# A change to a kernel

A Trainium2 kernel in raw Bass. Each change is traced through the code before it is run; then its result is given, and at the end why.

## The inputs

From the reference program:

~~~python
D_MODEL = 1024
BATCH = 1
SEQ = 512
DEPTH = 2
DEC_BATCH = 1
DEC_SEQ = 64
PAST_LEN = 128
CHUNK = 64
N_PAR_LAYERS = (DEPTH + 1) // 2
N_GM_LAYERS = DEPTH // 2
POOL_WINDOWS = (2, 4, 8, 16)
POOL_GROUPS = 4
POOL_GROUP_DIM = D_MODEL // 8
POOL_WIDTH = POOL_GROUPS * POOL_GROUP_DIM
POOL_STATE = max(POOL_WINDOWS) - 1
N_HEADS = 8
HEAD_DIM = D_MODEL // 16
N_KV_HEADS = 4
Q_PER_KV = N_HEADS // N_KV_HEADS
ATT_WIDTH = N_HEADS * HEAD_DIM
N_IDX_HEADS = 8
IDX_DIM = 64
TOPK_MAX = 256
Q_BLOCK = 128
ROPE_THETA = 500000.0
MIX_WIDTH = POOL_WIDTH + ATT_WIDTH
GM_CHUNK = 128
GM_HALF = D_MODEL
GM_GROUPS = 8
GM_GROUP_DIM = GM_HALF // GM_GROUPS
N_EXPERT_GROUPS = 4
EXPERTS_PER_GROUP = 8
N_EXPERTS = N_EXPERT_GROUPS * EXPERTS_PER_GROUP
TOPK_IN_GROUP = 2
D_EXPERT = D_MODEL // 4
MOE_BLOCK = 128
RMS_EPS = 1e-6
LN_EPS = 1e-5
kernel_name = "hybrid_pool_dsa_gmlp_hmoe_stream_step"
~~~

The reference program's inputs, by name, type and shape:

~~~text
x_prompt: float32 [1, 512, 1024]
x_sample: float32 [1, 64, 1024]
cache_k: float32 [1, 1, 128, 4, 64]
cache_v: float32 [1, 1, 128, 4, 64]
cache_idx_k: float32 [1, 1, 128, 64]
state_pool: float32 [1, 1, 15, 512]
norm_mix: float32 [2, 1024]
norm_ffn: float32 [2, 1024]
norm_final: float32 [1024]
par_w_in: float32 [1, 1024, 2120]
par_pool_w: float32 [1, 4, 128, 128]
par_pool_scale: float32 [1, 512]
par_w_out: float32 [1, 1024, 1024]
gm_w_in: float32 [1, 1024, 2048]
gm_ln_g: float32 [1, 1024]
gm_ln_b: float32 [1, 1024]
gm_ws: float32 [1, 8, 128, 128]
gm_bs: float32 [1, 8, 128]
gm_w_out: float32 [1, 1024, 1024]
moe_router_group: float32 [2, 1024, 4]
moe_router_expert: float32 [2, 1024, 32]
moe_w_gate: float32 [2, 32, 1024, 256]
moe_w_up: float32 [2, 32, 1024, 256]
moe_w_down: float32 [2, 32, 256, 1024]
~~~

## The kernel

This version passes the check below. Parts that the changes do not touch are left out, as marked.

~~~python
from contextlib import ExitStack
import numpy as np
import concourse.bass as bass
from concourse import mybir
F32 = mybir.dt.float32
F32R = mybir.dt.float32r
BF16 = mybir.dt.bfloat16
I32 = mybir.dt.int32
U32 = mybir.dt.uint32
ALU = mybir.AluOpType
ACT = mybir.ActivationFunctionType
AX = mybir.AxisListType
P = 128
D = 1024
C = D // P
TP, TS = 512, 64
T = TP + TS
PAST = 128
ROWS = [P] * (TP // P) + [TS]
T0 = [P * j for j in range(len(ROWS))]
NT = len(ROWS)
PW_ = 512
NG = 4
HIST = 15
NH, NKV, HD = 8, 4, 64
NIH = 8
QKV = 1608
QC = QKV // 4
OQ, OK_, OV, OQI, OKI, OWI = 0, 512, 768, 1024, 1536, 1600
NE, EG, NGRP = 32, 8, 4
FE = 256
BLK = 64
# ... lines 33 to 39 stand in the diff
NEG_SEL = -3.4e38
NEG = -1.0e30
LINE = HIST + TP + HIST + TS
XP0, XS0 = HIST, HIST + TP + HIST
HALF = T // 2
SCALE = HD ** -0.5
CON = {}
# ... lines 47 to 53 left out
def constants():
    con = np.zeros((P, NCON), np.float32)
    def put(name, a):
        lo, hi = CON[name]
# ... lines 58 to 81 left out
def build(nc, a, out):
    es = ExitStack()
    with es:
        sb = lambda name, shape, dt=F32: es.enter_context(nc.sbuf_tensor(name, shape, dt))
        sem = lambda name: es.enter_context(nc.semaphore(name))
        ps = [es.enter_context(nc.psum_tensor(f"bank{i}", [P, 512], F32)) for i in range(8)]
# ... lines 88 to 93 left out
        hT = sb("hT", [P, C, T])
        ring_at = place()
        ring = sb("ring", [P, 24576])
        mid = sb("mid", [P, 7168])
        dw_at = place()
        dw = sb("dw", [P, 2, C, 512])
# ... lines 100 to 103 left out
        pscale = sb("pscale", [P, NG])
# ... lines 105 to 107 left out
        cell = sb("cell", [1, 6])
        tab = sb("tab", [P, NPB, 2], I32)
        m8 = sb("m8", [P, 8])
        gates = sb("gates", [P, NT, 2])
        gix = sb("gix", [P, 2, 2], I32)
        six = sb("six", [P, 2, 2], I32)
        ovf = sb("ovf", [P, NOV + 2], I32)
        def c_(name, n=None):
            lo, hi = CON[name]
# ... lines 117 to 128 left out
        pool_out = rl.rearrange("p a n -> p (a n)").rearrange("p (a n) -> p a n", a=2)
        sm = cut(ring, 1024).rearrange("p (a n) -> p a n", a=2)
        pr = cut(ring, 1024).rearrange("p (a n) -> p a n", a=2)
        pT = cut(ring, 1024).rearrange("p (a n) -> p a n", a=2)
        kdc = pT.rearrange("p a n -> p (a n)")[:, 0:640].rearrange("p (a n) -> p a n", a=5)
        kd = cut(ring, 1024).rearrange("p (b a n) -> p b a n", b=2, a=4)
        at[0] = 8192
        R = cut(ring, NT * QKV).rearrange("p (j n) -> p j n", j=NT)
# ... lines 137 to 141 left out
        kic = cut(ring, 64)
# ... lines 143 to 148 left out
        wsr = ring[:, 20480:21504].rearrange("p (g n) -> p g n", g=8)
# ... lines 150 to 154 left out
        ckr = mid[:, 2048:2304]
        dT = mid[:, 0:4 * T].rearrange("p (g t) -> p g t", g=NG)
        line = mid[:, 2304:2304 + NG * LINE].rearrange("p (g t) -> p g t", g=NG)
# ... lines 158 to 211 left out
        s_con, s_small, s_xl = sem("con_loaded"), sem("small_loaded"), [sem(f"x_loaded{j}") for j in range(NT)]
        s_cache, s_gain, s_wr = sem("cache_loaded"), sem("gain_loaded"), sem("router_loaded")
        s_dw, s_dwf = [sem(f"dense_loaded{b}") for b in range(2)], sem("dense_used")
        s_pwl, s_gml = sem("pool_w_loaded"), sem("gmlp_small_loaded")
        s_ssq, s_h, s_tp, s_ht = sem("squares"), sem("rows_normed"), sem("rows_turned"), sem("hT_written")
# ... lines 217 to 220 left out
        s_res = sem("residual_added")
        s_pps, s_pev = sem("proj_done"), sem("proj_copied")
        s_dup, s_rope, s_tt, s_te = sem("keys_doubled"), sem("roped"), sem("heads_turned"), sem("heads_copied")
        s_is, s_ie, s_ia, s_mb = sem("index_scores"), sem("index_relu"), sem("index_added"), sem("mask_made")
        s_m0, s_pz = sem("mask0_made"), sem("line_zeroed")
        s_s, s_sm, s_nm, s_ex = sem("scores"), sem("scores_masked"), sem("neg_max"), sem("exp_done")
        s_pr, s_ptp, s_pte = sem("probs"), sem("probs_turned"), sem("probsT_copied")
        s_pv, s_oe = sem("pv_done"), sem("heads_out")
        s_pc, s_dt, s_yp, s_ype = sem("pool_chain"), sem("pool_diff"), sem("pool_y"), sem("pool_y_copied")
        s_pot, s_poe = sem("pool_state_turned"), sem("pool_state_copied")
# ... lines 231 to 237 left out
        s_wst, s_wsm, s_gps, s_gev = sem("ws_turned"), sem("ws_masked"), sem("gm_in_done"), sem("gelu_done")
# ... lines 239 to 243 left out
        s_xg = [[sem(f"gathered{l}{b}") for b in range(2)] for l in L2]
        s_sc = [[sem(f"scattered{l}{b}") for b in range(2)] for l in L2]
# ... lines 246 to 250 left out
        s_cry, o_cry = ([sem(f"{n}{l}") for l in L2] for n in ("carried", "ov_carried"))
        o_wgu, o_wd, o_xg, o_t, o_te, o_gu = ([sem(f"ov_{n}{l}") for l in L2] for n in
                                              ("gate_up_loaded", "down_loaded", "gathered", "turned", "xT", "gate_up"))
# ... lines 254 to 269 stand in the diff
        @block.sync
        def _(sp):
            def dense(q):
                if q >= 2:
                    sp.wait_ge(s_dwf, q - 1)
                if q < 4:
                    lo = PW_ + order(q)
                    src = a["par_w_in"][0, :, lo:lo + QC].rearrange("(p c) n -> p c n", c=C)
                elif q == 4:
                    src = a["par_w_in"][0, :, 0:PW_].rearrange("(p c) n -> p c n", c=C)
                elif q < 7:
                    src = a["par_w_out"][0, :, (q - 5) * 512:(q - 4) * 512].rearrange("(c p) n -> p c n", c=C)
                elif q < 11:
                    lo = [1024, 1536, 0, 512][q - 7]
                    src = a["gm_w_in"][0, :, lo:lo + 512].rearrange("(p c) n -> p c n", c=C)
                else:
                    src = a["gm_w_out"][0, :, (q - 11) * 512:(q - 10) * 512].rearrange("(p c) n -> p c n", c=C)
                sp.dma_start(dw[:, q % 2, :, 0:src.shape[2]], src).then_inc(s_dw[q % 2], 16)
            def load_gain(n):
                src = [a["norm_mix"][0], a["norm_ffn"][0], a["norm_mix"][1], a["norm_ffn"][1], a["norm_final"]][n]
                if n:
                    sp.wait_ge(s_h, NT * n)
                sp.dma_start(gain[:, :], src.partition_broadcast(P)).then_inc(s_gain, 16)
            def load_router(l):
                if l:
                    sp.wait_ge(s_lg, 1)
                sp.dma_start(wr[:, :, 0:4], a["moe_router_group"][l].rearrange("(p c) n -> p c n", c=C)).then_inc(s_wr, 16)
                sp.dma_start(wr[:, :, 4:36], a["moe_router_expert"][l].rearrange("(p c) n -> p c n", c=C)).then_inc(s_wr, 16)
            def gate_ups(l, e0, dst, signal, ks=(0, 1)):
                for k in ks:
                    for lo, w in ((0, "moe_w_gate"), (FE, "moe_w_up")):
                        sp.dma_start(dst[:, k, :, lo:lo + FE], a[w][l, bass.ds(e0 + k, 1)]
                                     .rearrange("e (p c) n -> p (e c) n", c=C)).then_inc(signal, 16)
            def downs(l, e0, dst, signal):
                for k in range(2):
                    sp.dma_start(dst[:, k], a["moe_w_down"][l, bass.ds(e0 + k, 1)]
                                 .rearrange("e (p c) n -> p (e c) n", c=2)).then_inc(signal, 16)
            def store_rows(n, l):
                for j in range(NT):
                    sp.wait_ge(s_h, NT * n + j + 1)
                    sp.dma_start(h_rows[l][T0[j]:T0[j] + ROWS[j], :], row(n, j)[0:ROWS[j], :]).then_inc(s_hst[j % 2], 16)
            def experts(l):
# ... lines 312 to 334 left out
                with sp.If(npairs > 0):
                    with sp.Fori(0, npairs) as m:
                        sp.wait_ge(o_d[l], m + 1)
                        es_ = [sp.value_load(ovf[0:1, bass.ds(2 * m + k, 1)], min_val=0, max_val=NE - 1) for k in range(2)]
                        for k, e in enumerate(es_):
                            for lo, w in ((0, "moe_w_gate"), (FE, "moe_w_up")):
                                sp.dma_start(wgu[1][:, k, :, lo:lo + FE], a[w][l, bass.ds(e, 1)]
                                             .rearrange("e (p c) n -> p (e c) n", c=C)).then_inc(o_wgu[l], 16)
# ... lines 343 to 350 left out
            def combine(l):
                sp.wait_ge(s_moe[l], 1)
                for j in range(NT):
# ... lines 354 to 369 stand in the diff
            load_router(0)
            sp.wait_ge(s_ssq, NT)
            sp.dma_start(pw[:, :, :], a["par_pool_w"][0].rearrange("g c d -> c g d")).then_inc(s_pwl, 16)
            load_gain(1)
            for q in range(2, 7):
                dense(q)
            sp.wait_ge(s_rope, 2 * NT)
            for o, lo, w in ((2, OK_, 256), (3, OV, 256), (4, OKI, 64)):
                dst = out[o][0, 0] if o == 4 else out[o][0, 0].rearrange("t h d -> t (h d)")
                sp.dma_start(dst.rearrange("(j p) n -> p j n", p=P), R[:, 0:4, lo:lo + w]).then_inc(s_kvo, 16)
                dst = out[o + 4][0, 0] if o == 4 else out[o + 4][0, 0].rearrange("t h d -> t (h d)")
                sp.dma_start(dst, R[0:TS, 4, lo:lo + w]).then_inc(s_kvo, 16)
            sp.wait_ge(s_poe, 1)
            for k in range(2):
                sp.dma_start(out[5 + 4 * k][0, 0], pool_out[0:HIST, k, :]).then_inc(s_poo, 16)
            sp.wait_ge(s_kvo, 16 * 6)
            sp.wait_ge(s_poo, 16 * 2)
            sp.wait_ge(s_pv, NU)
# ... lines 388 to 396 left out
            for b in range(2):
                sp.dma_start(*((lng, a["gm_ln_g"][0].partition_broadcast(P)) if b else
                               (lnb, a["gm_ln_b"][0].partition_broadcast(P)))).then_inc(s_gml, 16)
            sp.dma_start(wsr, a["gm_ws"][0].rearrange("g t s -> t g s")).then_inc(s_gml, 16)
# ... lines 401 to 403 left out
            sp.wait_ge(s_res, 15)
# ... lines 405 to 407 left out
            sp.dma_start(out[10][0, 0], v[0:TS, 4, :]).then_inc(s_gvo, 16)
# ... lines 409 to 430 left out
        def _(pool):
# ... lines 432 to 439 left out
            pool.memset(line[:, :, 0:HIST], 0.0).then_inc(s_pz, 1)
            link(pool.memset(index[:, 0, 0:P], 0.0))
            pool.memset(index[0:64, 0, 64:P], NEG).then_inc(s_m0, 1)
            pool.wait_ge(s_pev, NPROJ)
            pool.wait_ge(s_pz, 1)
            pool.wait_ge(s_te, 1)
            for g in range(NG):
# ... lines 447 to 453 left out
                pool.tensor_tensor(dst[:, XP0:XP0 + 16], src[:, XP0:XP0 + 16], c_("rcnt", NG)[:, g, :], ALU.mult)
                link(pool.tensor_scalar(dst[:, XP0 + 16:LINE], src[:, XP0 + 16:LINE], 1.0 / w, None, ALU.mult))
                pool.tensor_tensor(dT[:, g, 0:TP], dst[:, XP0:XP0 + TP], line[:, g, XP0:XP0 + TP], ALU.subtract)
                link(pool.tensor_tensor(dT[:, g, TP:T], dst[:, XS0:LINE], line[:, g, XS0:LINE], ALU.subtract))
                pool.nop().then_inc(s_dt, 1)
            def carry(signal, to, before):
                pool.wait_ge(signal, before)
                pool.tensor_tensor(cell[:, to:to + 1], cell[:, 4:5], cell[:, 5:6], ALU.add).then_inc(signal, 1)
# ... lines 462 to 473 stand in the diff
                take_index(six[:, b, :], l, i, n)
                pool.indirect_dma_start(y_rows[l], bass.IndirectOffsetOnAxis(ap=six[:, b, 1:2], axis=0), yb[:, b, :], None,
                                        bounds_check=2 * T - 1, oob_is_err=False).then_inc(s_sc[l][b], 16)
            def weights_low(q):
                for k in range(2):
                    pool.wait_ge(s_hi, 2 * (q - 7) + k + 1)
                    part = dw[:, q % 2, 4 * k:4 * k + 4, :]
# ... lines 481 to 486 left out
            for l in range(2):
# ... lines 488 to 491 left out
                gather(l, 0, 0, 0)
                gather(l, 1, 1, 1)
                def step(i, b):
                    gather(l, i + 2, b, 2 * i + 2, i + 1)
                    scatter(l, i, b, 2 * i + 3)
# ... lines 497 to 525 stand in the diff
                    for j in range(NT):
                        hT_low(j, s_ht, 2 * NT)
                    for q in range(8, 12):
# ... lines 529 to 533 left out
        def _(act):
            def copy(dst, src):
                return act.activation(dst, src, ACT.Copy)
            def split(q):
                act.wait_ge(s_dw[q % 2], 16 * (q // 2 + 1))
                if q in (8, 9):
                    act.wait_ge(s_res, 15)
                elif q > 9:
                    act.wait_ge(s_dwf, q - 1)
                for k in range(2):
                    copy(high[q - 7][:, 4 * k:4 * k + 4, :], dw[:, q % 2, 4 * k:4 * k + 4, :]).then_inc(s_hi, 1)
            def turned(j, parts):
# ... lines 546 to 550 left out
            def norm(n):
                def square(j):
                    if n == 0:
                        act.wait_ge(s_xl[j], 16)
                    else:
                        act.wait_ge(s_res, [0, 10, 15, 25, 30][n] - NT + j + 1)
                    act.activation(junk[0:ROWS[j], :], x[0:ROWS[j], j, :], ACT.Square, scale=D ** -0.5,
                                   accum_out=st[0:ROWS[j], j:j + 1]).then_inc(s_ssq, 1)
                    act.wait_ge(s_ssq, NT * n + j + 1)
                    act.activation(st[0:ROWS[j], 5 + j:6 + j], st[0:ROWS[j], j:j + 1], ACT.Sqrt, bias=eps[0:ROWS[j], 0:1]).then_inc(s_rs, 1)
                def hT_copy(j):
                    act.wait_ge(s_tp, NT * n + j + 1)
                    turned(j, n == 2).then_inc(s_ht, 1)
                square(0)
                for j in range(NT):
                    if j + 1 < NT:
                        square(j + 1)
                    if n < 4:
                        hT_copy(j)
            act.wait_ge(s_eps, 2)
            norm(0)
            for task in tasks:
                if task[0] == "proj":
# ... lines 574 to 580 stand in the diff
                    act.wait_ge(s_pps, n + 1)
                    acc = ps[4 + n % 4]
                    if m % 2 == 0:
                        copy(line[:, g, XP0:XP0 + HALF], acc[:, 0:HALF]).then_inc(s_pev, 1)
                    else:
                        copy(line[:, g, XP0 + HALF:XP0 + TP], acc[:, 0:TP - HALF])
                        copy(line[:, g, XS0:LINE], acc[:, TP - HALF:HALF]).then_inc(s_pev, 1)
                elif task[0] == "turn":
# ... lines 589 to 592 left out
                    if i == 0:
                        copy(kiTs[:, 0:PAST], b0[:, 0, :])
                        copy(line[:, :, XS0 - HIST:XS0], ps[0][:, 128:192].rearrange("p (g n) -> p g n", g=4)[:, :, 0:HIST])
                        copy(kTs[:, :, 0:PAST], b1).then_inc(s_te, 1)
                    elif i < 6:
# ... lines 598 to 600 left out
                        copy(dst, b1[:, 0, 0:ROWS[j]]).then_inc(s_te, 1)
                    else:
# ... lines 603 to 605 left out
                        copy(dst, b1[:, :, 0:ROWS[j]]).then_inc(s_te, 1)
# ... lines 607 to 614 left out
            def exp(u):
# ... lines 616 to 620 left out
                act.activation(pr[0:r, u % 2, 0:n], sm[0:r, u % 2, 0:n], ACT.Exp, bias=st[0:r, 10 + u % 2:11 + u % 2],
                               scale=SCALE, accum_out=st[0:r, 12 + u % 2:13 + u % 2]).then_inc(s_ex, 1)
            def probsT(u):
                b = u // NH
                act.wait_ge(s_ptp, u + 1)
                if u >= 2:
                    act.wait_ge(s_pv, u - 1)
                src, dst = (z.rearrange("p (c n) -> p c n", c=4) for z in (ps[u % 2][:, :], pT[:, u % 2, :]))
                if b < 4:
                    copy(dst[:, 0:b + 1, :], src[:, 0:b + 1, :]).then_inc(s_pte, 1)
                else:
                    copy(dst[:, 0, 0:TS], src[:, 0, 0:TS])
                    copy(dst[0:TS, 1, 0:TS], src[0:TS, 1, 0:TS]).then_inc(s_pte, 1)
            def heads(k):
# ... lines 635 to 640 stand in the diff
                    exp(u + 1)
# ... lines 642 to 658 stand in the diff
                act.activation(gsm[:, :, 1:2], gdf[:, :, 0:1], ACT.Exp).then_inc(s_ge, 1)
                def turned(i, b, first=False):
                    act.wait_ge(s_xt, i + 1 + PAIRS * l)
                    if not first:
                        act.wait_ge(s_gud, i - 1 + PAIRS * l)
                    for k in range(2):
                        ins = copy(xT[:, b, 4 * k:4 * k + 4, :], ps[k][:, :].rearrange("p (c t) -> p c t", c=4))
                    ins.then_inc(s_xte, 1)
                def rest(i, b, g, first=False, last=False):
# ... lines 668 to 674 left out
                    if not first:
                        act.wait_ge(s_sc[l][b], 16 * g)
                    copy(yb[:, b, 512:1024], ps[7][:, :]).then_inc(s_yea, 1)
# ... lines 678 to 686 left out
                npairs = act.value_load(ovf[0:1, NOV + 1:NOV + 2], min_val=0, max_val=NOV // 2)
                with act.If(npairs > 0):
                    with act.Fori(0, npairs) as m:
                        act.wait_ge(o_t[l], m + 1)
                        for k in range(2):
                            ins = copy(xT[:, 0, 4 * k:4 * k + 4, :], ps[k][:, :].rearrange("p (c t) -> p c t", c=4))
                        ins.then_inc(o_te[l], 1)
# ... lines 694 to 699 stand in the diff
            norm(1)
            experts(0)
            split(7)
            norm(2)
# ... lines 704 to 722 left out
            def gated(j):
                act.wait_ge(s_gt, j + 1)
                turned(j, True).then_inc(s_gte, 1)
# ... lines 726 to 741 left out
        def _(dve):
# ... lines 743 to 753 left out
            def norm(n, first=None):
                if first:
                    first(0)
                dve.wait_ge(s_gain, 16 * (n + 1))
                for j in range(NT):
                    r = ROWS[j]
                    if first and j + 1 < NT:
                        first(j + 1)
                    dve.wait_ge(s_rs, NT * n + j + 1)
                    inverse_root(r, st[0:r, j:j + 1], st[0:r, 5 + j:6 + j], 1e-6, st[0:r, 14 + j:15 + j])
                    if j >= 2 and n in (0, 2):
                        dve.wait_ge(s_tp, NT * n + j - 1)
                    dve.scalar_tensor_tensor(row(n, j)[0:r, :], x[0:r, j, :], st[0:r, 14 + j:15 + j], gain[0:r, :],
                                             ALU.mult, ALU.mult).then_inc(s_h, 1)
            def rope(j, lo, nh, dup, dst_n):
# ... lines 769 to 779 left out
                link(dve.tensor_tensor(x2, t[2], t[3], ALU.add))
                if j >= 2:
                    dve.wait_ge(s_tt, dst_n - 1)
                dve.tensor_copy(dup[0], dup[1]).then_inc(s_rope, 1)
# ... lines 784 to 796 stand in the diff
                                       R[0:ROWS[j], j, OKI:OKI + HD].unsqueeze(1).to_broadcast([ROWS[j], 2, HD])), j + 1)
            def index_add(b):
                r, n = ROWS[b], nkeys(b)
                acc = index[0:r, b, 0:n]
                for h in range(NIH):
                    u = IDX_TILES.index(b) * NIH + h
                    dve.wait_ge(s_ie, u + 1)
                    wi = R[0:r, b, OWI + h:OWI + h + 1]
                    if h == 0:
                        dve.tensor_scalar(acc, rl[0:r, u % 2, 0:n], wi, None, ALU.mult).then_inc(s_ia, 1)
                    else:
                        dve.scalar_tensor_tensor(acc, rl[0:r, u % 2, 0:n], wi, acc, ALU.mult, ALU.add).then_inc(s_ia, 1)
                    dve.wait_ge(s_ia, u + 1)
            def top_k(b):
                r, n = ROWS[b], nkeys(b)
                acc = index[0:r, b, 0:n]
# ... lines 813 to 817 left out
                dve.tensor_scalar(acc, acc, 0.5 * (NEG_SEL + NEG_ADM), NEG, ALU.is_gt, ALU.mult).then_inc(s_mb, 1)
# ... lines 819 to 821 left out
            for j in range(NT):
                dve.wait_ge(s_pev, 3 * NT + j + 1)
# ... lines 824 to 829 left out
            def masked(u):
# ... lines 831 to 839 left out
                dve.tensor_tensor_reduce(sm[0:r, u % 2, 0:n], ps[2 + u % 2][0:r, 0:n], index[0:r, b, 0:n], 1.0, -3.0e38,
                                         ALU.add, ALU.max, st[0:r, 20 + u % 2:21 + u % 2]).then_inc(s_sm, 1)
# ... lines 842 to 852 left out
            for u in range(NU):
                if u + 1 < NU:
                    masked(u + 1)
                normed(u)
            def dense_out(k):
                for n in range(2 * NT):
                    hf, j = n // NT, n % NT
# ... lines 860 to 866 stand in the diff
                link(dve.memset(lgp, NEG))
                link(dve.tensor_copy(ls, ps[4][:, 0:180].rearrange("p (j n) -> p j n", j=NT)))
                link(dve.tensor_copy(lgp[:, :, 0:4], ls[:, :, 0:4]))
# ... lines 870 to 873 left out
                link(dve.tensor_tensor(lem, bc("egrp"), igf.to_broadcast([P, NT, NE]), ALU.not_equal))
                link(dve.scalar_tensor_tensor(lem, lem, NEG, ls[:, :, 4:36], ALU.mult, ALU.add))
# ... lines 876 to 883 left out
                dve.tensor_tensor(mbf, oh[0], oh[1], ALU.add).then_inc(s_m, 1)
# ... lines 885 to 914 left out
                dve.tensor_scalar(tab[:, :, :], ps[5][:, 192:192 + 2 * NPB].rearrange("p (q v) -> p q v", v=2), float(OOB), None,
                                  ALU.add).then_inc(s_tabc, 1)
# ... lines 917 to 922 left out
                dve.tensor_scalar(ovf[:, NOV + 1:NOV + 2], ovf[:, NOV + 1:NOV + 2], 1, None, ALU.logical_shift_right).then_inc(s_ovf, 1)
# ... lines 924 to 929 left out
            def experts(l):
                def pair(i, b, g, first=False):
# ... lines 932 to 940 left out
                    if not first:
                        dve.wait_ge(s_sc[l][b], 16 * g)
# ... lines 943 to 949 left out
                npairs = dve.value_load(ovf[0:1, NOV + 1:NOV + 2], min_val=0, max_val=NOV // 2)
                with dve.If(npairs > 0):
                    with dve.Fori(0, npairs) as m:
                        dve.wait_ge(o_sg[l], m + 1)
                        dve.tensor_tensor(hh, sg, ps[2][:, FE:2 * FE], ALU.mult).then_inc(o_h[l], 1)
# ... lines 955 to 960 stand in the diff
            def combine(l, j):
                r = ROWS[j]
                dve.wait_ge(s_cl[j], 16 * (l + 1))
                link(dve.scalar_tensor_tensor(x[0:r, j, :], cb[0:r, j, 0, :], gates[0:r, j, 0:1], x[0:r, j, :],
                                              ALU.mult, ALU.add))
                dve.scalar_tensor_tensor(x[0:r, j, :], cb[0:r, j, 1, :], gates[0:r, j, 1:2], x[0:r, j, :],
                                         ALU.mult, ALU.add).then_inc(s_res, 1)
            def zero_logits(l):
                dve.wait_ge(s_res, 15 * l + 10)
# ... lines 970 to 976 left out
            dve.wait_ge(s_wst, 1)
# ... lines 978 to 981 left out
            dve.wait_ge(s_gml, 48)
            for j in range(NT):
# ... lines 984 to 994 left out
                dve.scalar_tensor_tensor(v[0:r, j, :], v[0:r, j, :], st[0:r, 51 + j:52 + j], lnb[0:r, :], ALU.mult, ALU.add).then_inc(s_ln, 1)
            def mix_out(j):
                r = ROWS[j]
                dve.wait_ge(s_mx, j + 1)
                if j == 0:
                    dve.wait_ge(s_small, 32)
# ... lines 1001 to 1026 left out
        def _(pe):
            def turn(dst, src, k):
                return pe.transpose(dst, src, ident[0:k, 0:k])
            def norm_turn(n, j):
                r = ROWS[j]
                pe.wait_ge(s_h, NT * n + j + 1)
                if j >= 2:
                    pe.wait_ge(s_ht, NT * n + j - 1)
                for c in range(C):
# ... lines 1036 to 1043 stand in the diff
                         for left, right in ((hTh, high[q - 7]), (hTh, dwl[:, q % 2]), (hTl, high[q - 7]))]
# ... lines 1045 to 1050 stand in the diff
                    pe.wait_ge(s_lo, 2 * (q - 6))
                pe.wait_ge(s_dw[q % 2], 16 * (q // 2 + 1))
            for task in tasks:
                if task[0] == "proj":
                    _, q, j = task
                    n, r = NT * q + j, ROWS[j]
                    if j == 0:
                        dense_ready(q)
# ... lines 1059 to 1068 stand in the diff
                elif task[0] == "pool":
                    m = task[1]
                    n, g = 20 + m, m // 2
                    if m == 0:
                        dense_ready(4)
                    pe.wait_ge(s_pev, n - 3)
                    for c in range(C):
                        ins = pe.matmul(ps[4 + n % 4][:, 0:HALF], dw[:, 0, c, g * P:(g + 1) * P],
                                        hT[:, c, (m % 2) * HALF:(m % 2 + 1) * HALF], start=(c == 0), stop=(c == C - 1))
                    ins.then_inc(s_pps, 1)
                    if m == 7:
                        pe.wait_ge(s_pps, n + 1)
                        pe.nop().then_inc(s_dwf, 1)
                elif task[0] == "turn":
# ... lines 1083 to 1085 left out
                    if i == 0:
                        pe.wait_ge(s_ht, NT)
                        pe.wait_ge(s_dup, 1)
# ... lines 1089 to 1107 left out
                else:
# ... lines 1109 to 1114 left out
                    lo = 64 * (h % 2)
                    keys = kiTs if b == 4 else kiT
                    pe.matmul(ps[2 + u % 2][0:ROWS[b], 0:nkeys(b)], qiT[lo:lo + 64, h // 2, T0[b]:T0[b] + ROWS[b]],
                              keys[lo:lo + 64, 0:nkeys(b)], start=True, stop=True).then_inc(s_is, 1)
            def scores(u):
                b, h = u // NH, u % NH
                if u >= 2:
                    pe.wait_ge(s_sm, u - 1)
                else:
                    pe.wait_ge(s_ie, 4 * NIH)
                    pe.wait_ge(s_te, 11)
                lo, g = 64 * (h % 2), h // 2
                keys = kTs if b == 4 else kT
                pe.matmul(ps[2 + u % 2][0:ROWS[b], 0:nkeys(b)], qT[lo:lo + 64, g, T0[b]:T0[b] + ROWS[b]],
                          keys[lo:lo + 64, g, 0:nkeys(b)], start=True, stop=True).then_inc(s_s, 1)
            def chunks(b):
                if b == 4:
                    return [(P, vc[:, :]), (TS, R[0:TS, 4, OV:OV + 256])]
                return [(P, R[:, c, OV:OV + 256]) for c in range(b + 1)]
            def probs_turn(u):
                b = u // NH
                r = ROWS[b]
                pe.wait_ge(s_pr, u + 1)
                if u >= 2:
                    pe.wait_ge(s_pte, u - 1)
# ... lines 1140 to 1172 stand in the diff
                else:
# ... lines 1174 to 1179 stand in the diff
                    q, r = 5 + 6 * k + hf, ROWS[j]
                    if j == 0:
                        dense_ready(q)
# ... lines 1183 to 1194 stand in the diff
                        pe.nop().then_inc(s_dwf, 1)
            def route(l):
                n = 2 * l + 1
                pe.wait_ge(s_wr, 32 * (l + 1))
                for j in range(NT + 1):
                    if j < NT:
                        norm_turn(n, j)
                    if j:
                        i, r = j - 1, ROWS[j - 1]
                        pe.wait_ge(s_ht, NT * n + i + 1)
# ... lines 1205 to 1228 left out
            def experts(l):
# ... lines 1230 to 1250 left out
                def turned(i, b, g, first=False):
                    pe.wait_ge(s_xg[l][b], 16 * g)
# ... lines 1253 to 1287 left out
                with pe.If(npairs > 0):
                    with pe.Fori(0, npairs) as m:
                        pe.wait_ge(o_xg[l], 16 * m + 16)
                        turn_rows(0).then_inc(o_t[l], 1)
# ... lines 1292 to 1297 left out
                        pe.wait_ge(o_wd[l], 32 * m + 32)
                        down(0).then_inc(o_d[l], 1)
                with pe.Else():
# ... lines 1301 to 1320 stand in the diff
                if j == 0:
                    dense_ready(q)
                if n >= 4:
# ... lines 1324 to 1326 left out
                split_product(ps[4 + n % 4][0:r, :], q, j).then_inc(s_gps, 1)
# ... lines 1328 to 1341 left out
            def gated_turn(j):
# ... lines 1343 to 1346 left out
                    pe.wait_ge(s_gte, j - 1)
                for c in range(C):
                    ins = turn(ps[2 * (j % 2) + c // 4][:, (c % 4) * P:(c % 4) * P + r], v[0:r, j, c:D:C], r)
# ... lines 1350 to 1355 stand in the diff
            gm_in(3 * NT)
            for j in range(NT):
                if j + 1 < NT:
# ... lines 1359 to 1382 left out
~~~

## The check

Each version is built for the chip and then run in the instruction-level simulator with its race detector on. The run must end, and the outputs must be finite and agree with the reference within bounds. A version can fail by a data race, a semaphore race, a deadlock, NaN or inf, wrong values, a read of memory that it has not written, or a refusal by the build. The simulator fills memory that was never written with NaN and refuses most reads of bytes that still belong to an earlier tile.

## Change 1, to the kernel above

~~~diff
--- before.py
+++ after.py
@@ -33,7 +33,7 @@
 PAIRS = NE * BLK // P
 MAIN = NE * BLK
 NOV = 18
-NPB = PAIRS + NOV // 2
+NPB = PAIRS + NOV // 2 + 1
 OOB = 1 << 15
 TK_P, TK_S = 128, 48
 NEG_ADM = -3.0e38
@@ -254,16 +254,18 @@
         o_sg, o_h, o_ht, o_hte, o_d, o_y, o_sc = ([sem(f"ov_{n}{l}") for l in L2] for n in
                                                   ("silu", "hidden", "hid_turned", "hiddenT", "down", "y", "scattered"))
         IDX_TILES = [1, 2, 3, 4]
-        tasks = [("turn", 0)]
-        tasks += [("proj", q, j) for q in (0, 1) for j in range(NT)]
+        tasks = [("proj", 0, 0), ("proj", 0, 1), ("turn", 0)] + [("proj", 0, j) for j in range(2, NT)]
+        tasks += [("proj", 1, j) for j in range(NT)]
         tasks += [("proj", 2, 0)] + [("turn", 1 + j) for j in range(NT)]
         idx = lambda b: [("index", (b - 1) * NIH + h) for h in range(NIH)]
         tasks += idx(1) + [("proj", 2, 1), ("proj", 2, 2)] + idx(2) + [("proj", 2, 3), ("proj", 2, 4), ("proj", 3, 0)]
         tasks += idx(3) + [("proj", 3, j) for j in range(1, NT)] + [("pool", m) for m in range(4)]
         tasks += [("turn", 6 + j) for j in range(NT)] + idx(4) + [("pool", m) for m in range(4, 8)]
         NPROJ = 28
+        out_bank = lambda k, n: ps[4 + (n + (0 if k else 2)) % 4]
         nkeys = lambda b: PAST + TS if b == 4 else P * (b + 1)
         NU = NT * NH
+        POOL_U = 22
         def order(q):
             return (3 - q) * QC
         block = es.enter_context(nc.Block())
@@ -354,16 +356,17 @@
                     sp.dma_start(cb[0:ROWS[j], j], y_rows[l][2 * T0[j]:2 * (T0[j] + ROWS[j]), :]
                                  .rearrange("(p k) n -> p k n", k=2)).then_inc(s_cl[j], 16)
             sp.dma_start(x[:, 0, :], a["x_prompt"][0, 0:P, :]).then_inc(s_xl[0], 16)
+            load_gain(0)
             sp.dma_start(con[:, :], a["con"]).then_inc(s_con, 16)
-            load_gain(0)
-            for j in range(1, 4):
+            sp.dma_start(x[:, 1, :], a["x_prompt"][0, P:2 * P, :]).then_inc(s_xl[1], 16)
+            dense(0)
+            for j in range(2, 4):
                 sp.dma_start(x[:, j, :], a["x_prompt"][0, P * j:P * j + P, :]).then_inc(s_xl[j], 16)
             sp.dma_start(x[0:TS, 4, :], a["x_sample"][0]).then_inc(s_xl[4], 16)
             sp.dma_start(kic, a["cache_idx_k"][0, 0]).then_inc(s_cache, 16)
             sp.dma_start(ckr, a["cache_k"][0, 0].rearrange("s h d -> s (h d)")).then_inc(s_cache, 16)
             sp.dma_start(vc, a["cache_v"][0, 0].rearrange("s h d -> s (h d)")).then_inc(s_cache, 16)
             sp.dma_start(sp15[:, :], a["state_pool"][0, 0]).then_inc(s_cache, 16)
-            dense(0)
             dense(1)
             sp.dma_start(pscale[:, :], a["par_pool_scale"][0].rearrange("(g p) -> p g", p=P), allow_slow_non_contiguous=True).then_inc(s_small, 16)
             sp.dma_start(gbias[:, :], a["gm_bs"][0].rearrange("g t -> t g"), allow_slow_non_contiguous=True).then_inc(s_small, 16)
@@ -462,12 +465,12 @@
             def take_index(dst, l, i, n):
                 pool.tensor_copy(dst, tab[:, bass.ds(i, 1), :].rearrange("p a v -> p (a v)")).then_inc(s_cry[l], 1)
                 carry(s_cry[l], 2 * l, 2 * n + 1)
-            def gather(l, i, b, n, turned=None):
+            def gather(l, i, b, n, turned=None, signal=None):
                 if turned is not None:
                     pool.wait_ge(s_xt, turned + PAIRS * l)
                 take_index(gix[:, b, :], l, i, n)
                 pool.indirect_dma_start(xg[:, b, :], None, h_rows[l], bass.IndirectOffsetOnAxis(ap=gix[:, b, 0:1], axis=0),
-                                        bounds_check=T - 1, oob_is_err=False).then_inc(s_xg[l][b], 16)
+                                        bounds_check=T - 1, oob_is_err=False).then_inc(signal or s_xg[l][b], 16)
             def scatter(l, i, b, n):
                 pool.wait_ge(s_yea, i + 1 + PAIRS * l)
                 pool.wait_ge(s_yed, i + 1 + PAIRS * l)
@@ -497,29 +500,35 @@
                 with pool.Fori(0, PAIRS // 2 - 1) as r:
                     step(2 * r, 0)
                     step(2 * r + 1, 1)
-                scatter(l, PAIRS - 2, 0, 2 * PAIRS - 2)
-                scatter(l, PAIRS - 1, 1, 2 * PAIRS - 1)
+                gather(l, PAIRS, 0, 2 * PAIRS - 2, PAIRS - 1, o_xg[l])
+                scatter(l, PAIRS - 2, 0, 2 * PAIRS - 1)
+                scatter(l, PAIRS - 1, 1, 2 * PAIRS)
                 pool.wait_ge(s_ovf, l + 1)
                 npairs = pool.value_load(ovf[0:1, NOV + 1:NOV + 2], min_val=0, max_val=NOV // 2)
                 with pool.If(npairs > 0):
+                    pool.tensor_tensor(cell[:, 2 * l + 1:2 * l + 2], cell[:, 4:5], cell[:, 5:6], ALU.add).then_inc(o_cry[l], 1)
                     with pool.Fori(0, npairs) as m:
-                        pool.tensor_copy(gix[:, 0, :], tab[:, bass.ds(m + PAIRS, 1), :].rearrange("p a v -> p (a v)")).then_inc(o_cry[l], 1)
-                        carry(o_cry[l], 2 * l + 1, 6 * m + 1)
+                        pool.wait_ge(o_t[l], m + 1)
+                        carry(o_cry[l], 2 * l + 1, 7 * m + 1)
+                        pool.tensor_copy(gix[:, 0, :], tab[:, bass.ds(m + PAIRS + 1, 1), :].rearrange("p a v -> p (a v)")).then_inc(o_cry[l], 1)
+                        carry(o_cry[l], 2 * l + 1, 7 * m + 3)
                         pool.indirect_dma_start(xg[:, 0, :], None, h_rows[l], bass.IndirectOffsetOnAxis(ap=gix[:, 0, 0:1], axis=0),
                                                 bounds_check=T - 1, oob_is_err=False).then_inc(o_xg[l], 16)
                         pool.wait_ge(o_y[l], 2 * m + 2)
                         pool.wait_ge(s_sc[l][0], 16 * PAIRS // 2)
-                        carry(o_cry[l], 2 * l + 1, 6 * m + 2)
+                        carry(o_cry[l], 2 * l + 1, 7 * m + 4)
                         pool.tensor_copy(six[:, 0, :], tab[:, bass.ds(m + PAIRS, 1), :].rearrange("p a v -> p (a v)")).then_inc(o_cry[l], 1)
-                        carry(o_cry[l], 2 * l + 1, 6 * m + 4)
+                        carry(o_cry[l], 2 * l + 1, 7 * m + 6)
                         pool.indirect_dma_start(y_rows[l], bass.IndirectOffsetOnAxis(ap=six[:, 0, 1:2], axis=0), yb[:, 0, :], None,
                                                 bounds_check=2 * T - 1, oob_is_err=False).then_inc(o_sc[l], 16)
                         pool.wait_ge(o_sc[l], 16 * m + 16)
-                        carry(o_cry[l], 2 * l + 1, 6 * m + 5)
+                        pool.wait_ge(o_xg[l], 16 * m + 32)
+                        carry(o_cry[l], 2 * l + 1, 7 * m + 7)
                 with pool.Else():
                     pass
                 for b in range(2):
                     pool.wait_ge(s_sc[l][b], 16 * PAIRS // 2)
+                pool.wait_ge(o_xg[l], 16)
                 pool.nop().then_inc(s_moe[l], 1)
                 if l == 0:
                     weights_low(7)
@@ -574,7 +583,12 @@
                     _, q, j = task
                     n = NT * q + j
                     act.wait_ge(s_pps, n + 1)
-                    copy(R[0:ROWS[j], j, order(q):order(q) + QC], ps[4 + n % 4][0:ROWS[j], 0:QC]).then_inc(s_pev, 1)
+                    if ROWS[j] == P:
+                        copy(R[:, j, order(q):order(q) + QC], ps[4 + n % 4][:, 0:QC]).then_inc(s_pev, 1)
+                    else:
+                        h = QC // 2
+                        copy(R[0:TS, j, order(q):order(q) + h], ps[4 + n % 4][0:TS, 0:h])
+                        copy(R[0:TS, j, order(q) + h:order(q) + QC], ps[4 + n % 4][TS:P, 0:h]).then_inc(s_pev, 1)
                 elif task[0] == "pool":
                     m = task[1]
                     g, n = m // 2, 20 + m
@@ -635,6 +649,17 @@
                 b, g = k // NKV, k % NKV
                 act.wait_ge(s_pv, 2 * k + 2)
                 copy(hT[:, 4 + g, T0[b]:T0[b] + ROWS[b]], ps[4 + k % 2][:, 0:ROWS[b]]).then_inc(s_oe, 1)
+            def pool_state():
+                act.wait_ge(s_pot, 1)
+                for k in range(2):
+                    ins = copy(pool_out[0:HIST, k, :], ps[6 + k][0:HIST, :])
+                ins.then_inc(s_poe, 1)
+                act.wait_ge(s_small, 32)
+            def pool_map(m):
+                act.wait_ge(s_yp, m + 1)
+                g = m // 2
+                act.activation(hT[:, g, (m % 2) * HALF:(m % 2 + 1) * HALF], ps[6 + m % 2][:, 0:HALF], ACT.Copy,
+                               scale=pscale[:, g:g + 1]).then_inc(s_ype, 1)
             exp(0)
             for u in range(NU):
                 if u + 1 < NU:
@@ -642,17 +667,11 @@
                 probsT(u)
                 if u % 2 == 0 and u:
                     heads(u // 2 - 1)
+                if u == POOL_U + 1:
+                    pool_state()
+                elif POOL_U + 1 < u <= POOL_U + 9:
+                    pool_map(u - POOL_U - 2)
             heads(NU // 2 - 1)
-            act.wait_ge(s_pot, 1)
-            for k in range(2):
-                ins = copy(pool_out[0:HIST, k, :], ps[6 + k][0:HIST, :])
-            ins.then_inc(s_poe, 1)
-            act.wait_ge(s_small, 32)
-            for m in range(8):
-                act.wait_ge(s_yp, m + 1)
-                g = m // 2
-                act.activation(hT[:, g, (m % 2) * HALF:(m % 2 + 1) * HALF], ps[6 + m % 2][:, 0:HALF], ACT.Copy,
-                               scale=pscale[:, g:g + 1]).then_inc(s_ype, 1)
             def experts(l):
                 act.wait_ge(s_nrm4, l + 1)
                 act.activation(gex[:, :, :], ls[:, :, 0:4], ACT.Exp)
@@ -694,6 +713,7 @@
                         act.wait_ge(o_gu[l], m + 1)
                         act.activation(sg, ps[2][:, 0:FE], ACT.Silu).then_inc(o_sg[l], 1)
                         act.wait_ge(o_d[l], m + 2)
+                        act.wait_ge(s_sc[l][0], 16 * PAIRS // 2)
                         copy(yb[:, 0, 512:1024], ps[7][:, :]).then_inc(o_y[l], 1)
                 with act.Else():
                     pass
@@ -784,13 +804,15 @@
             dve.wait_ge(s_con, 16)
             dve.tensor_copy(cbf[:, 0, :], c_("upper"))
             dve.tensor_copy(cbf[:, 1, :], c_("ones")).then_inc(s_bf, 1)
-            dve.wait_ge(s_cache, 64)
-            dve.tensor_copy(kdc[:, 0, :].rearrange("p (b n) -> p b n", b=2), kic.unsqueeze(1).to_broadcast([P, 2, HD]))
-            for g in range(NKV):
-                ins = dve.tensor_copy(kdc[:, 1 + g, :].rearrange("p (b n) -> p b n", b=2),
-                                      ckr[:, g * HD:(g + 1) * HD].unsqueeze(1).to_broadcast([P, 2, HD]))
-            ins.then_inc(s_dup, 1)
-            norm(0)
+            def double_cached(j):
+                if j == 3:
+                    dve.wait_ge(s_cache, 64)
+                    dve.tensor_copy(kdc[:, 0, :].rearrange("p (b n) -> p b n", b=2), kic.unsqueeze(1).to_broadcast([P, 2, HD]))
+                    for g in range(NKV):
+                        ins = dve.tensor_copy(kdc[:, 1 + g, :].rearrange("p (b n) -> p b n", b=2),
+                                              ckr[:, g * HD:(g + 1) * HD].unsqueeze(1).to_broadcast([P, 2, HD]))
+                    ins.then_inc(s_dup, 1)
+            norm(0, double_cached)
             for j in range(NT):
                 dve.wait_ge(s_pev, NT + j + 1)
                 rope(j, OQI, NIH + 1, (kdi[0:ROWS[j], j % 2, :].rearrange("p (b n) -> p b n", b=2),
@@ -860,7 +882,11 @@
                     r = ROWS[j]
                     dve.wait_ge(s_ops, 10 * k + n + 1)
                     xs = x[0:r, j, hf * 512:hf * 512 + 512]
-                    dve.tensor_tensor(xs, xs, ps[4 + n % 4][0:r, :], ALU.add).then_inc(s_res, 1)
+                    if k or r == P:
+                        dve.tensor_tensor(xs, xs, out_bank(k, n)[0:r, :], ALU.add).then_inc(s_res, 1)
+                    else:
+                        dve.tensor_tensor(xs[:, 0:256], xs[:, 0:256], out_bank(k, n)[0:r, 0:256], ALU.add)
+                        dve.tensor_tensor(xs[:, 256:512], xs[:, 256:512], out_bank(k, n)[r:P, 0:256], ALU.add).then_inc(s_res, 1)
             def route(l):
                 bc = lambda name: c_(name)[:, 0:NE].unsqueeze(1).to_broadcast([P, NT, NE])
                 dve.wait_ge(s_lg, l + 1)
@@ -955,6 +981,7 @@
                         dve.wait_ge(o_ht[l], m + 1)
                         dve.tensor_copy(hhT[:, 0], ps[4][:, 0:256].rearrange("p (c n) -> p c n", c=2)).then_inc(o_hte[l], 1)
                         dve.wait_ge(o_d[l], m + 2)
+                        dve.wait_ge(s_sc[l][0], 16 * PAIRS // 2)
                         dve.tensor_copy(yb[:, 0, 0:512], ps[6][:, :]).then_inc(o_y[l], 1)
                 with dve.Else():
                     pass
@@ -1036,8 +1063,8 @@
                     ins = turn(ps[2 * (j % 2) + c // 4][:, (c % 4) * P:(c % 4) * P + r], row(n, j)[0:r, c:D:C], r)
                 ins.then_inc(s_tp, 1)
             pe.wait_ge(s_con, 16)
-            for j in range(NT):
-                norm_turn(0, j)
+            norm_turn(0, 0)
+            norm_turn(0, 1)
             def split_product(acc, q, j):
                 cols = slice(T0[j], T0[j] + ROWS[j])
                 steps = [(c, left, right) for c in range(C)
@@ -1045,6 +1072,17 @@
                 for n, (c, left, right) in enumerate(steps):
                     ins = pe.matmul(acc, left[:, c, cols], right[:, c, :],
                                     start=(n == 0), stop=(n == len(steps) - 1))
+                return ins
+            def plain_product(bank, q, j, w):
+                r = ROWS[j]
+                for c in range(C):
+                    lhs = hT[:, c, T0[j]:T0[j] + r]
+                    if r == P:
+                        ins = pe.matmul(bank[:, 0:w], lhs, dw[:, q % 2, c, 0:w], start=(c == 0), stop=(c == C - 1))
+                        continue
+                    for k in range(2):
+                        ins = pe.matmul(bank[64 * k:64 * k + 64, 0:w // 2], lhs, dw[:, q % 2, c, k * w // 2:(k + 1) * w // 2],
+                                        start=(c == 0), stop=(c == C - 1))
                 return ins
             def dense_ready(q):
                 if q >= 7:
@@ -1059,10 +1097,10 @@
                     pe.wait_ge(s_ht, j + 1)
                     if n >= 4:
                         pe.wait_ge(s_pev, n - 3)
-                    for c in range(C):
-                        ins = pe.matmul(ps[4 + n % 4][0:r, 0:QC], hT[:, c, T0[j]:T0[j] + r], dw[:, q % 2, c, 0:QC],
-                                        start=(c == 0), stop=(c == C - 1))
-                    ins.then_inc(s_pps, 1)
+                    plain_product(ps[4 + n % 4], q, j, QC).then_inc(s_pps, 1)
+                    if q == 0 and j < 2:
+                        for i in ((2,), (3, 4))[j]:
+                            norm_turn(0, i)
                     if j == NT - 1:
                         pe.wait_ge(s_pps, n + 1)
                         pe.nop().then_inc(s_dwf, 1)
@@ -1140,33 +1178,28 @@
                 for c, (k, _) in enumerate(chunks(b)):
                     ins = turn(ps[u % 2][0:k, c * P:c * P + r], pr[0:r, u % 2, c * P:c * P + k], r)
                 ins.then_inc(s_ptp, 1)
-            def values(u):
-                b, h = u // NH, u % NH
-                r, k2, lo = ROWS[b], u // 2, 64 * (h % 2)
-                pe.wait_ge(s_pte, u + 1)
+            def values(k2):
+                b, g = k2 // NKV, k2 % NKV
+                r = ROWS[b]
+                pe.wait_ge(s_pte, 2 * k2 + 2)
                 if k2 >= 2:
                     pe.wait_ge(s_oe, k2 - 1)
                 else:
                     pe.wait_ge(s_pev, NPROJ)
                 ch = chunks(b)
-                g = h // 2
                 for c, (k, vals) in enumerate(ch):
-                    ins = pe.matmul(ps[4 + k2 % 2][lo:lo + 64, 0:r], vals[:, g * HD:(g + 1) * HD],
-                                    pT[0:k, u % 2, c * P:c * P + r], start=(c == 0), stop=(c == len(ch) - 1))
-                ins.then_inc(s_pv, 1)
-            scores(0)
-            scores(1)
-            for u in range(NU):
-                probs_turn(u)
-                if u + 2 < NU:
-                    scores(u + 2)
-                values(u)
-            for g in range(NG):
-                turn(ps[6][0:HIST, g * P:(g + 1) * P], line[:, g, XP0 + TP - HIST:XP0 + TP], P)
-                ins = turn(ps[7][0:HIST, g * P:(g + 1) * P], line[:, g, LINE - HIST:LINE], P)
-            ins.then_inc(s_pot, 1)
-            pe.wait_ge(s_pwl, 16)
-            for m in range(8):
+                    for i in range(2):
+                        ins = pe.matmul(ps[4 + k2 % 2][64 * i:64 * i + 64, 0:r], vals[:, g * HD:(g + 1) * HD],
+                                        pT[0:k, i, c * P:c * P + r], start=(c == 0), stop=(c == len(ch) - 1))
+                        if c == len(ch) - 1:
+                            ins.then_inc(s_pv, 1)
+            def pool_state():
+                for g in range(NG):
+                    turn(ps[6][0:HIST, g * P:(g + 1) * P], line[:, g, XP0 + TP - HIST:XP0 + TP], P)
+                    ins = turn(ps[7][0:HIST, g * P:(g + 1) * P], line[:, g, LINE - HIST:LINE], P)
+                ins.then_inc(s_pot, 1)
+                pe.wait_ge(s_pwl, 16)
+            def pool_map(m):
                 pe.wait_ge(s_dt, m // 2 + 1)
                 if m < 2:
                     pe.wait_ge(s_poe, 1)
@@ -1174,6 +1207,18 @@
                     pe.wait_ge(s_ype, m - 1)
                 pe.matmul(ps[6 + m % 2][:, 0:HALF], pw[:, m // 2, :], dT[:, m // 2, (m % 2) * HALF:(m % 2 + 1) * HALF],
                           start=True, stop=True).then_inc(s_yp, 1)
+            scores(0)
+            scores(1)
+            for u in range(NU):
+                probs_turn(u)
+                if u + 2 < NU:
+                    scores(u + 2)
+                if u % 2:
+                    values(u // 2)
+                if u == POOL_U:
+                    pool_state()
+                elif POOL_U < u <= POOL_U + 8:
+                    pool_map(u - POOL_U - 1)
             def dense_out(k, ready):
                 for n in range(2 * NT):
                     hf, j = n // NT, n % NT
@@ -1183,12 +1228,8 @@
                     ready(n, j)
                     if n >= 4:
                         pe.wait_ge(s_res, 15 * k + n - 3)
-                    if k:
-                        ins = split_product(ps[4 + n % 4][0:r, :], q, j)
-                    else:
-                        for c in range(C):
-                            ins = pe.matmul(ps[4 + n % 4][0:r, :], hT[:, c, T0[j]:T0[j] + r], dw[:, q % 2, c, :],
-                                            start=(c == 0), stop=(c == C - 1))
+                    acc = out_bank(k, n)
+                    ins = split_product(acc[0:r, :], q, j) if k else plain_product(acc, q, j, 512)
                     ins.then_inc(s_ops, 1)
                     if j == NT - 1:
                         pe.wait_ge(s_ops, 10 * k + n + 1)
@@ -1301,20 +1342,20 @@
                     pass
             def mixer_ready(n, j):
                 if n < NT:
-                    pe.wait_ge(s_oe, NKV * (j + 1))
+                    pe.wait_ge(s_oe, NKV * (j + 1) if n < 2 else NU // 2)
                 if n == 0:
                     pe.wait_ge(s_ype, 8)
-                    pe.wait_ge(s_oe, NU // 2)
             dense_out(0, mixer_ready)
             route(0)
             experts(0)
-            for j in range(NT):
-                norm_turn(2, j)
-            pe.wait_ge(s_gml, 48)
-            pe.wait_ge(s_ht, 3 * NT)
-            for g in range(8):
-                ins = turn(ps[g // 4][:, (g % 4) * P:(g % 4 + 1) * P], wsr[:, g, :], P)
-            ins.then_inc(s_wst, 1)
+            norm_turn(2, 0)
+            norm_turn(2, 1)
+            def ws_turn():
+                pe.wait_ge(s_gml, 48)
+                pe.wait_ge(s_ht, 3 * NT)
+                for g in range(8):
+                    ins = turn(ps[g // 4][:, (g % 4) * P:(g % 4 + 1) * P], wsr[:, g, :], P)
+                ins.then_inc(s_wst, 1)
             def gm_in(n):
                 q, j = 7 + n // NT, n % NT
                 r = ROWS[j]
@@ -1350,6 +1391,10 @@
                 ins.then_inc(s_gt, 1)
             for n in range(2 * NT):
                 gm_in(n)
+                if n + 2 < NT:
+                    norm_turn(2, n + 2)
+                elif n == NT - 1:
+                    ws_turn()
             for j in range(NT):
                 gm_in(2 * NT + j)
                 mix(j)
~~~

### Trace

1. Hunks in order.
- `NPB` 25 to 26: `tab`, `ps[5][:, 192:192 + 2 * NPB]`.
- `tasks`: ("turn", 0) moves behind two projections. New `out_bank` and `POOL_U`.
- SP: gain, x and `dense(0)` loads reordered.
- Pool: `gather` takes a `signal`; a 17th gather is issued early on `o_xg`; the overflow loop counts `o_cry` by 7.
- ACT: the 64-row projection is copied in two halves; `pool_state` and `pool_map` enter the attention loop; a `s_sc` wait is added in overflow.
- DVE: cached keys are doubled inside `norm(0)`; the residual add is halved for 64 rows; `s_sc` wait.
- PE: `norm_turn`s interleaved, `plain_product`, paired `values`, pool work inside attention, new banks for `dense_out(0)`, `ws_turn` after five `gm_in`.

2. Table. `PAIRS` = 32*64/128 = 16, so rows 0..25. PSUM columns 192..243 fit the bank. The largest index is `m + PAIRS + 1` = 8+17 = 25, in range. Row 25 should come out as `OOB`, because no slot can fall in it and the copy adds `float(OOB)`. The one-hot that fills it is left out.

3. Start. PE turns rows 0 and 1, then proj(0,0) waits for `s_ht` 1 and `dense(0)`, then turns row 2. Proj(0,1) follows, then rows 3 and 4. Could DVE starve this? DVE row 4 waits for `s_tp` 3, given by row 2's turn, which needs only `s_ht` 1, `s_h` 3 and dw. ACT's `norm(0)` waits for no `s_pps`. `double_cached(3)` runs before row 2 is normed and waits for `s_cache` 64; those loads on SP wait for nothing. Turn 0 still waits for `s_dup` and `s_ht` 5. `s_tp` and `s_pev` rise in the same order as before. No cycle.

4. `plain_product` for 64 rows. M = 64, outputs at partitions 0..63 and 64..127 of one bank, widths 201 or 256. The two accumulation groups are interleaved. Does one `start` clear the other's bits? The Trainium skill's PSUM page says the zero region is per bank and written quadrant, and that groups in different quadrants are independent. These take quadrants 0-1 and 2-3.
The ACT copies have 201 columns on both sides. The DVE add reads x (SBUF) and `out_bank(k, n)[r:P, 0:256]` (PSUM, start 64). The Vector page's hang needs two SBUF tensor inputs in different quadrants; there is only one here. Only the second half increments, and the Trainium skill calls ACT and DVE strict FIFO. Closed.

5. Paired `values`. At odd u PE waits for `s_pte` 2*k2+2 and writes both halves of `ps[4 + k2 % 2]`. `s_pv` rises after the i=0 chain, then after i=1. First trips: probsT(2) waits for `s_pv` 1, given by values(0) at u=1, which needs only `s_pte` 2. In the middle, values(11) at u=23 needs `s_oe` 10, from heads(9) at ACT u=20. At the end, values(19) at u=39 needs `s_oe` 18, heads(17) at ACT u=36. `s_pv` = u-1 covers the last read of the buffer being replaced, since matmuls complete in order. `g = k2 % 4` equals the old h//2.

6. Pool work in attention. PE `pool_state` at u=22 writes `ps[6]` and `ps[7]`; values(0) already waited for `s_pev` 28, and scores, probs and values use banks 2-3, 0-1 and 4-5. ACT copies at u=23. PE pool_map(m) at u=23+m waits for `s_ype` m-1, from ACT's pool_map(m-2) at u=22+m; that ACT trip needs `s_ptp` 23+m and scores(23+m), issued by PE by u=22+m. So no cycle in the printed waits. Pool's `s_dt` is gated by `s_pev`, `s_pz` and `s_te` in the printed lines; a few of its lines are left out.

7. `pool_out` aliases `rl`. Might ACT overwrite it while DVE still adds index scores? scores(0) waits for `s_ie` 32, and each `index_add` step waits for its own `s_ia`. The double-buffered relu lets its last trips finish only once tile 4's additions are well under way, so DVE has entered `index_add(4)` before any `masked(u)` can proceed. Being in order, it ends that contiguous function first. ACT's u=23 depends on much later DVE work. Ordered.

8. `out_bank(0, n)`: banks 6,7,4,5,6.... n=0 and 1 wait for `s_ype` 8 and `s_oe` 4, 8; n=2 (bank 4) waits for `s_oe` 20. From n=4 `s_res` n-3 guards reuse. The DVE read uses the same function.

9. GMLP. norm_turn(2, n+2) follows gm_in(n), in banks 0-3 against 4-7. The old `s_ht` 15 wait stood before every `gm_in`; now it is in `ws_turn`, after n=4. Which line makes gm_in(0) wait for hTh and hTl? The lines after `if n >= 4:` are left out. hTl comes from Pool through `hT_low`, which `s_ht` does not cover, so a wait must stand somewhere there. A per-row one is consistent with both orders; it cannot be confirmed.
gm_in(4) needs a gelu release from ACT, which needs norm_turn(2,4), issued after gm_in(2): no printed cycle.

10. Main MoE counts. Take n starts at `s_cry` 2n. The loop ends with scatter n=29; then gather n=30, scatters 31 and 32. The gather waits for `s_xt` 15, so xg slot 0 has been read by pair 14. With no overflow the gather names only out-of-range rows; Pool still waits for `o_xg` 16 before `s_moe`.

11. Overflow counts. One initial increment; trip m waits for 7m+1, 7m+3, 7m+4, 7m+6, 7m+7 and ends at 7m+8 = 7(m+1)+1. `o_xg`: PE needs 16m+16; the gather for m+1 is issued after `o_t` m+1, so early increments cannot meet PE's wait. Pool ends at 16m+32. Closed.

12. Is `yb[:, 0]` still protected? In trip 0 the added `s_sc[l][0]` 128 covers the eight main scatters. In trip 1, Pool has issued the gather for trip 1 before scatter 0. ACT's printed waits are `o_t` 2, `o_gu` 2, `o_d` 3 and `s_sc` 128, and none is `o_sc`. Before, the next gather followed `o_sc`, so PE could not run ahead. Now scatter 0's read of `yb[:, 0]` and ACT's trip-1 write have no printed ordering. SP and PE lines that might hold one are left out.
That needs `npairs` >= 2. Assignments are 576*2 = 1152 over 32 experts, 36 each against 64 slots, so several overflowing experts would need strong imbalance. With near-balanced routing the body runs zero or one time.

13. Other banks in trip 0: `ps[6]` and `ps[7]` of pair 15 are read before ACT's `o_te` and DVE's `o_h`, each in FIFO order, ahead of PE's overflow `down(0)`. Ordered.

14. Ranking: the only fault found is the conditional `yb` race of step 12, met only with two overflow pairs; the unseen `gm_in` wait is the other risk. The riskiest access on every run is PE's new use of banks 6 and 7 inside attention, closed by `pe.wait_ge(s_pev, NPROJ)`. The forecast is a pass, with a race as the alternative.

Verdict before the run: it passes the check (chance of passing: 68 in 100).

### Result

The version passed the check.

## Why change 1 passed

A near version failed with a data race:

~~~text
RaceCondition: Single-core race (core 0)
WRITE(mid) without proper synchronization with prior op READ(mid) that updates scattered10 to 128, but this WRITE only waited on scattered10 >= 112. The prior op is SDMA packets on SWDGE queue 0 (qPoolDynamic) engines 0,1,2,3,4,5,6,7,8,9,10,11,12,13,14,15 (#64 on engine 0).
Prior Instruction I-1006 :  PL DMACopy out=[dt.float32@y_rows1_set:[[1024, 1152], [1, 1024]]] in=[dt.float32@mid_set+4096:[[7168, 128], [1, 1024]], dt.int32@six_set+1:[[4, 128], [1, 1]], R[Pool_val_1151_1004]] queue=qPoolDynamic mode=Copy oob_is_err=False cce_op=AluOpType.bypass single_packet=False ant_dge_precooked=False  update:S[scattered10]+=16
[cut]
~~~

From that version to this one (the hunks that bear on the fault; one other is left out):

~~~diff
--- before.py
+++ after.py
@@ -713,4 +714,5 @@
                         act.activation(sg, ps[2][:, 0:FE], ACT.Silu).then_inc(o_sg[l], 1)
                         act.wait_ge(o_d[l], m + 2)
+                        act.wait_ge(s_sc[l][0], 16 * PAIRS // 2)
                         copy(yb[:, 0, 512:1024], ps[7][:, :]).then_inc(o_y[l], 1)
                 with act.Else():
@@ -980,4 +982,5 @@
                         dve.tensor_copy(hhT[:, 0], ps[4][:, 0:256].rearrange("p (c n) -> p c n", c=2)).then_inc(o_hte[l], 1)
                         dve.wait_ge(o_d[l], m + 2)
+                        dve.wait_ge(s_sc[l][0], 16 * PAIRS // 2)
                         dve.tensor_copy(yb[:, 0, 0:512], ps[6][:, :]).then_inc(o_y[l], 1)
                 with dve.Else():
~~~

The weak place is the first overflow pair's write into `yb[:, 0]`, which lies in `mid`. The eighth main scatter of slot 0, `scatter(l, PAIRS - 2, 0, 2 * PAIRS - 1)`, reads that buffer and raises `s_sc[l][0]` to 128. The highest main-loop wait on that slot by ACT or DVE is 16*7 = 112.

In the earlier kernel the first overflow gather was issued after both last scatters on the Pool queue, and the overflow copies depended on it through `o_xg`. The DMA page says a later descriptor's completion means earlier ones in that engine's queue have finished reading. That likely protected the write. This change issues the gather before those scatters, so its `o_xg` increment no longer says anything about them.

`act.wait_ge(s_sc[l][0], 16 * PAIRS // 2)` and its `dve` twin restore the order by waiting for 128.

The near version lacks both lines. Its message names a write to `mid` that waited only for `scattered10 >= 112` against the scatter reaching 128. The writer is not named; it is likely one of the two overflow copies. The deciding rule, that a buffer's writer must be ordered after its last reader, comes from the message and the code.

On a chip. No chip run of this version is shown, and a pass in the simulator leaves that open.

The trace in hindsight. The forecast was right. Step 12 decided it: "In trip 0 the added `s_sc[l][0]` 128 covers the eight main scatters" names the wait that the near run shows to be needed. Step 11's counts recompute: start 1, seven increments a trip, last wait 7m+7. One phrase is too strong: step 5 says that values(0) "needs only `s_pte` 2", but its `else` branch also has `pe.wait_ge(s_pev, NPROJ)`. ACT raises that count in its task loop before `exp(0)`, so the conclusion of the step stands.

Steps 2, 6, 9 and 12 rested partly on left-out lines. The pass settles step 9's `gm_in` doubt only for this simulated run. Step 12's trip-1 doubt stays open: the printed lines show no `o_sc` wait by ACT or DVE, and whether two overflow pairs ran is not shown. The passing version has whatever that doubt amounts to.

To carry over. When a prefetch DMA is moved ahead of earlier DMAs on its queue, check which buffers relied on its completion to show that those DMAs had finished reading, and find an explicit wait for each.
